# A change to a kernel

A Trainium2 kernel in Tile. Each change is traced through the code before it is run; then its result is given, and at the end why.

## The inputs

From the reference program:

~~~python
D_MODEL = 1024
BATCH = 1
SEQ = 1024
DEPTH = 1
D_MIX = D_MODEL
D_SSM = D_MIX // 2
SSM_GROUP = 16
N_SSM_GROUPS = D_SSM // SSM_GROUP
SSM_STATE = 64
N_DIR = 2
D_FOURIER = D_MIX - D_SSM
N_FOURIER_HEADS = 4
FOURIER_HEAD_DIM = D_FOURIER // N_FOURIER_HEADS
D_FF = 2816
CONV_WIDTH = 3
RMS_EPS = 1e-6
DT_MIN = 1e-3
DT_MAX = 1e-1
kernel_name = "hymba_style_s5_fnet_convffn_encoder"
_drawn_inputs = setup_inputs
def setup_inputs(seed: int = 0) -> dict:
    key = jax.random.key(seed)
    ks = jax.random.split(key, 24)
    f32 = jnp.float32
    G, P, H = N_SSM_GROUPS, SSM_STATE, SSM_GROUP
    def nrm(k, shape, scale):
        return jax.random.normal(k, shape, f32) * scale
    x = jax.random.normal(ks[0], (BATCH, SEQ, D_MODEL), f32)
    g_mix = 1.0 + nrm(ks[1], (DEPTH, D_MODEL), 0.02)
    w_in = nrm(ks[2], (DEPTH, D_MODEL, D_MIX), D_MODEL ** -0.5)
    ssm_lam_re = -0.5 * jnp.exp(nrm(ks[3], (DEPTH, N_DIR, G, P), 0.05))
    n_idx = jnp.arange(P, dtype=f32)
    ssm_lam_im = math.pi * n_idx + nrm(ks[4], (DEPTH, N_DIR, G, P), 0.01)
    ssm_log_dt = jax.random.uniform(ks[5], (DEPTH, N_DIR, G), f32,
                                    math.log(DT_MIN), math.log(DT_MAX))
    b_scale = (2.0 * H) ** -0.5
    ssm_b_re = nrm(ks[6], (DEPTH, N_DIR, G, P, H), b_scale)
    ssm_b_im = nrm(ks[7], (DEPTH, N_DIR, G, P, H), b_scale)
    c_scale = P ** -0.5
    ssm_c_re = nrm(ks[8], (DEPTH, N_DIR, G, H, P), c_scale)
    ssm_c_im = nrm(ks[9], (DEPTH, N_DIR, G, H, P), c_scale)
    ssm_d = nrm(ks[10], (DEPTH, D_SSM), 1.0)
    w_glu = nrm(ks[11], (DEPTH, D_SSM, D_SSM), D_SSM ** -0.5)
    b_glu = nrm(ks[12], (DEPTH, D_SSM), 0.02)
    w_fourier = nrm(ks[13], (DEPTH, N_FOURIER_HEADS, FOURIER_HEAD_DIM, FOURIER_HEAD_DIM),
                    FOURIER_HEAD_DIM ** -0.5)
    w_out = nrm(ks[14], (DEPTH, D_MIX, D_MODEL), D_MIX ** -0.5)
    g_ffn = 1.0 + nrm(ks[15], (DEPTH, D_MODEL), 0.02)
    w_up = nrm(ks[16], (DEPTH, D_MODEL, 2 * D_FF), D_MODEL ** -0.5)
    conv_w = nrm(ks[17], (DEPTH, CONV_WIDTH, 2 * D_FF), CONV_WIDTH ** -0.5)
    conv_b = nrm(ks[18], (DEPTH, 2 * D_FF), 0.02)
    w_down = nrm(ks[19], (DEPTH, D_FF, D_MODEL), D_FF ** -0.5)
    g_final = 1.0 + nrm(ks[20], (D_MODEL,), 0.02)
    return {
        "x": x, "g_mix": g_mix, "w_in": w_in,
        "ssm_lam_re": ssm_lam_re, "ssm_lam_im": ssm_lam_im, "ssm_log_dt": ssm_log_dt,
        "ssm_b_re": ssm_b_re, "ssm_b_im": ssm_b_im, "ssm_c_re": ssm_c_re, "ssm_c_im": ssm_c_im,
        "ssm_d": ssm_d, "w_glu": w_glu, "b_glu": b_glu, "w_fourier": w_fourier,
        "w_out": w_out, "g_ffn": g_ffn, "w_up": w_up, "conv_w": conv_w, "conv_b": conv_b,
        "w_down": w_down, "g_final": g_final,
    }
def setup_inputs(seed=0):
    import zlib
    import numpy as np
    out = dict(_drawn_inputs(seed))
    spreads = {}
    factors = {'g_mix': 4.707,
     'ssm_lam_re': 8.0,
     'b_glu': 8.0,
     'g_ffn': 4.033,
     'conv_b': 4.046,
     'g_final': 2.95}
    for name, (base, spread) in spreads.items():
        noise = np.random.default_rng([zlib.crc32(name.encode()), seed]).standard_normal(out[name].shape)
        drawn = base * np.exp(spread * noise) if base else spread * noise
        out[name] = __import__('jax').numpy.asarray(drawn.astype(out[name].dtype))
    for name, factor in factors.items():
        out[name] = (out[name] * factor).astype(out[name].dtype)
    return out
~~~

## The kernel

This version passes the check below. Parts that the changes do not touch are left out, as marked.

~~~python
import math
from contextlib import ExitStack
import numpy as np
import concourse.bass as bass
import concourse.tile as tile
from concourse import mybir
from concourse.masks import make_identity
from concourse._compat import with_exitstack
F32 = mybir.dt.float32
F32R = mybir.dt.float32r
I32 = mybir.dt.int32
BF16 = mybir.dt.bfloat16
AF = mybir.ActivationFunctionType
ALU = mybir.AluOpType
PSUM = bass.MemoryType.PSUM
DRAM = bass.MemoryType.DRAM
P = 128
L = 1024
D = 1024
NS = 8
NCH = 128
D_FF = 2816
NFF = D_FF // P
G = 32
EPS = 1e-6
MAGIC = 12582912.0
LA = 4
NBM = 3
NTM = 2
NWP = 5
NSPLIT = 9
NTAB = 1026
NT4 = 9
MODE = "x"
ON = {
    "V":
        "cb01 cb11 cb23 cb32 cb33 pa00 pa01 pa10 pa100 pa101 pa11 pa110 pa120 pa121 pa130 pa131 pa140 pa141 pa151 pa20 "
        "pa21 pa30 pa40 pa41 pa51 pa60 pa61 pa70 pa71 pa81 pa91 pb00 pb110 pb121 pb130 pb140 pb141 pb150 pb151 pb20 "
        "pb30 pb41 pb50 pb60 pb70 pb71 pb80 pb90 ph4 ra10 ra101 ra11 ra130 ra140 ra150 ra21 ra31 ra40 ra41 ra51 ra60 "
        "ra61 ra71 ra81 ta10 ta11 ta140 ta150 ta20 ta21 ta31 ta80 tc00 tc110 tc120 tc130 tc131 tc50 tc61 tc81 td100 "
        "td11 td111 td131 td141 td151 td21 td30 td40 td50 td60 td61 td70 td80 td90 tw00 tw10 tw11 tw150 tw40 tw51 tw70 "
        "tw71 tw81 vv10 vv20 win00 win31 win40 win70 wo100 wo102 wo103 wo110 wo113 xa11 xa110 xa111 xa120 xa130 xa140 "
        "xa150 xa151 xa50 xa51 xa61 xa70 xa71 xa80 xa91 xm00 xm01 xm10 xm101 xm11 xm111 xm121 xm141 xm20 xm21 xm30 xm31 "
        "xm40 xm41 xm50 xm51 xm60 xm61 xm71 xm81 yl01 yl30 zl00 zl10 zl11 zl20 zl21 zl31 ",
    "G":
        "cb03 cb12 cb13 cb22 cb31 pa150 pa50 pa80 pa90 pb01 pb10 pb111 pb120 pb31 pb40 pb81 pb91 ph2 ra00 ra01 ra100 "
        "ra110 ra111 ra120 ra151 ra20 ra50 ra70 ta01 ta100 ta101 ta110 ta111 ta120 ta121 ta131 ta141 ta151 ta30 ta40 "
        "ta41 ta50 ta51 ta60 ta61 ta70 ta71 ta81 ta91 tc10 tc101 tc11 tc111 tc121 tc140 tc141 tc150 tc20 tc30 tc40 tc41 "
        "tc60 tc70 tc71 tc80 tc91 td00 td01 td10 td101 td110 td120 td121 td130 td140 td150 td20 td41 td51 td91 tw01 "
        "tw100 tw101 tw110 tw111 tw120 tw121 tw130 tw131 tw140 tw141 tw151 tw20 tw21 tw30 tw31 tw60 tw61 tw80 tw91 vv00 "
        "vv01 vv21 win10 win11 win20 win41 win51 win60 win71 wo101 xa00 xa01 xa10 xa100 xa101 xa121 xa131 xa141 xa20 "
        "xa30 xa31 xa41 xa60 xa81 xa90 xm100 xm110 xm120 xm130 xm131 xm140 xm150 xm151 xm70 xm91 yl00 yl10 yl11 yl20 "
        "yl31 zl01 zl30 ",
    "AV":
        "ns2 ",
    "FG":
        "ns5 ",
}
OPT = {key: eng for eng, keys in ON.items() for key in keys.split()}
SEQ = (
    "LG N:0 LX:1 LX:2 LX:3 LW:0 LX:4 LX:5 PR LX:6 N:1 N:2 PO N:3 LX:7 LW:1 N:4 IF N:5 N:6 PH PT:4 U:0:0 PW N:7 PT:2 "
    "GS RC CR GO ME RB P:0 U:1:0 OM:3 U:0:1 P:2 OM:1 LU:0 I:0 OM:0 T:0 U:1:1 P:1 P:3 I:1 P:4 I:2 T:1 U:3 S:0 O:0 "
    "T:3 S:1 U:2 T:2 LU:1 OM:2 T:4 P:5 I:3 T:5 I:4 S:2 O:1 P:6 S:3 OM:5 OM:4 I:5 T:6 VI:2 OM:6 S:4 T:7 O:2 O:3 VI:0 "
    "P:7 VI:3 P:8 FA:0 S:5 I:6 VI:1 O:4 P:9 S:6 LU:2 I:7 OM:7 P:10 O:5 S:7 T:8 F FB:0 FC:0 I:8 I:9 P:11 T:9 O:6 "
    "FA:1 FB:1 FC:1 S:8 OM:9 FA:2 LU:3 T:10 FB:2 O:7 OM:8 FA:3 HL:1 HL:0 T:11 HL:7 FC:2 P:12 T:12 FB:3 I:10 O:8 "
    "HL:4 OM:10 T:13 I:12 S:9 HL:6 I:11 FC:3 P:13 S:11 O:9 P:14 HL:2 WL:0 S:10 OM:11 OM:15 WB:0:1 WL:1 I:14 P:15 "
    "HL:3 T:14 I:13 OM:12 HL:5 T:15 O:10 S:12 S:13 I:15 O:11 OM:13 S:14 WB:0:5 S:15 WB:1:5 WB:0:0 ZS:2 ZS:1 WB:0:4 "
    "O:12 OM:14 O:13 O:14 WB:0:7 O:15 WB:1:4 WB:0:6 ZS:0 ZS:3 WB:0:3 WB:0:2 WB:1:3 WB:1:7 WB:1:2 WB:1:0 WB:1:1 "
    "WB:1:6 "
)
def bc(ap, axis, n):
    ap = ap.unsqueeze(axis)
    shape = list(ap.shape)
    shape[axis] = n
    return ap.broadcast_to(shape)
@with_exitstack
def encoder_block(
    ctx: ExitStack,
    tc: tile.TileContext,
    x, g_mix, w_in, lam_re, lam_im, log_dt, b_re, b_im, c_re, c_im,
    d_skip, w_glu, b_glu, w_four, w_out, g_ffn, w_up, conv_w, conv_b,
    w_down, g_final, hdft, dtab, alt, dmask, out,
    dbg=None,
):
    nc = tc.nc
    V, A, PE, GP = nc.vector, nc.scalar, nc.tensor, nc.gpsimd
    ps = ctx.enter_context(tc.tile_pool(name="ps", bufs=4, space=PSUM))
    dram = ctx.enter_context(tc.tile_pool(name="dram", bufs=1, space=DRAM))
    const = ctx.enter_context(tc.tile_pool(name="const", bufs=1))
    outer = ctx.enter_context(tc.tile_pool(name="outer", bufs=1))
    big_ = tc.tile_pool(name="big", bufs=1, side="right")
    big = big_.__enter__()
    def opt(key, default):
        v = OPT.get(key, default)
        return {"V": V, "G": GP}.get(v, v) if isinstance(v, str) else v
    chain = {}
    last_mm = [None]
    def bank(name):
        return ps.tile([P, 512], F32, name=name, tag="bank_a")
    def bank2(name):
        return ps.tile([P, 512], F32, name=name, tag="bank_b")
    def after(ins, prev):
        tc.add_manual_dep(
            ins.ins, prev.ins.name,
            mybir.DependencyInfo(mybir.DependencyClass.NoSync, mybir.DependencyReason.DATA),
            reason="issue order",
        )
    def mm(o, lhsT, rhs, start, stop, key=None, skip=False):
        i = PE.matmul(o, lhsT, rhs, start=start, stop=stop, skip_group_check=skip)
        last_mm[0] = i
        if key is not None:
            if key in chain:
                after(i, chain[key])
            chain[key] = i
        return i
    def t4(name, dt=F32, shape=(P, 1024)):
        return outer.tile(list(shape), dt, name=name, tag="t4", bufs=NT4)
    ident = const.tile([P, P], F32, name="ident")
    make_identity(nc, ident)
    def gbc(src, t, prev=None):
        i = nc.sync.dma_start(t, src.partition_broadcast(P))
        if prev is not None:
            after(i, prev)
        return t
    def split(dst_hi, dst_lo, src, eng=V):
        A.activation(dst_hi, src, AF.Copy)
        return eng.tensor_sub(dst_lo, src, dst_hi.bitcast(F32))
    st_chain = []
    def st_load(i):
        if st_chain:
            after(i, st_chain[-1])
        st_chain.append(i)
    def load_split(src, a, name, w=None, eng=V, g=None, geng=None):
        st = outer.tile([P, 512], F32, name=name + "_st", tag="st", bufs=5)
        sv = st.rearrange("p (a b) -> p a b", a=a) if a > 1 else st
        st_load(nc.sync.dma_start(sv, src))
        if g is not None:
            if geng == "A":
# ... lines 139 to 142 left out
        if w is None:
            w = outer.tile([P, 2, 512], F32R, name=name, tag="wp", bufs=NWP)
        split(w[:, 0], w[:, 1], st, eng)
        return w.rearrange("p t (a b) -> p t a b", a=a) if a > 1 else w
    def load_cols(src, c0, name, eng=(V, V), g=None, geng=(None, None)):
        v = src[:, c0:c0 + P].rearrange("(k p) c -> p k c", p=P)
        return [load_split(v[:, 4 * i:4 * i + 4], 4, f"{name}_{i}", eng=eng[i],
                           g=None if g is None else g[:, 4 * i:4 * i + 4], geng=geng[i]) for i in range(2)]
    def rstd_of(ss, name, parts=0):
        v = const.tile([P, 1], F32, name=name + "_v", tag="rs_v", bufs=2)
        V.tensor_scalar(v, ss[:, 0:1], -0.5 / D, -0.5 * EPS, ALU.mult, ALU.add)
        for i in range(1, parts):
            V.tensor_scalar(v, ss[:, i:i + 1], -0.5 / D, v, ALU.mult, ALU.add)
        y = const.tile([P, 1], F32, name=name + "_y", tag="rs_y", bufs=2)
        t = const.tile([P, 1], F32, name=name + "_t", tag="rs_t", bufs=2)
        V.tensor_scalar(y.bitcast(I32), v.bitcast(I32), -0.5, float(0x5F3759DF - 0x40400000), ALU.mult, ALU.add)
        for _ in range(3):
            V.tensor_scalar(t, y, y, v, ALU.mult, ALU.mult)
            V.tensor_scalar(y, t, 1.5, y, ALU.add, ALU.mult)
        return y
    def normed(src, gb, name, alloc):
        ss = const.tile([P, 1], F32, name=name + "_ss", tag="ss", bufs=2)
        hg = alloc(name + "_hg")
        xs = alloc(name + "_xs")
        GP.tensor_mul(hg, src, gb)
        A.activation(xs, src, AF.Square, accum_out=ss)
        r = rstd_of(ss, name)
        return hg, xs, r
    def norm_transpose(src, gb, s, xh, xl, name, alloc):
        hg, xs, r = normed(src, gb, name, alloc)
        V.tensor_scalar(xs, hg, r, None, ALU.mult)
        return transposed(xs, s, xh, xl, name)
    def transposed(xs, s, xh, xl, name, dg=None):
        for hf in range(2):
            pt = bank2(f"{name}_pt{hf}")
            for k in range(4):
                xk = xs[:, (4 * hf + k) * P:(4 * hf + k + 1) * P]
                if dg is None:
                    PE.transpose(pt[:, k * P:(k + 1) * P], xk, ident)
                else:
                    PE.matmul(pt[:, k * P:(k + 1) * P], xk, dg, start=True, stop=True)
            pv = pt.rearrange("p (k t) -> p k t", k=4)
            oh = xh[:, 4 * hf:4 * hf + 4, s * P:(s + 1) * P]
            ol = xl[:, 4 * hf:4 * hf + 4, s * P:(s + 1) * P]
            A.activation(oh, pv, AF.Copy)
            last = V.tensor_sub(ol, pv, oh.bitcast(F32))
        return last
    def proj(w, xh, xl, name, ns=(0, 1), pp=None, c0=0, c1=512, banks=bank):
        if pp is None:
            pp = {n: banks(f"{name}_{n}") for n in ns}
        for k in range(8):
            for wi, xx in ((0, xh), (0, xl), (1, xh)):
                for n in ns:
                    mm(pp[n][:, c0:c1], w[k // 4][:, wi, k % 4], xx[:, k, n * 512 + c0:n * 512 + c1],
                       start=(k == 0 and wi == 0 and xx is xh), stop=(k == 7 and wi == 1))
        return pp
    xv = x[0].rearrange("(c s) d -> s c d", s=NS)
    ov = out.rearrange("o (c s) d -> (o s) c d", s=NS)
    s5 = tc.tile_pool(name="s5", bufs=1)
    sp = s5.__enter__()
    def q(name, shape=(P, G), dt=F32, tag="q", bufs=13):
        return sp.tile(list(shape), dt, name=name, tag=tag, bufs=bufs)
    def keep(name, shape=(P, G), dt=F32):
        return sp.tile(list(shape), dt, name=name)
    NG = 2
    NB = G // NG
    W = 130
    xh = big.tile([P, 8, L], F32R, name="xh", tag="x32", bufs=2)
    xl = big.tile([P, 8, L], F32R, name="xl", tag="x32", bufs=2)
    xrs = [t4(f"xr{s}") for s in range(NS)]
    nc.sync.dma_start(xrs[0], xv[0])
    gm = t4("gm") if MODE == "x" else None
    prow = outer.tile([G, 512], F32, name="prow", tag="st", bufs=5).rearrange("g (a n) -> g a n", a=4)
    if MODE == "w":
# ... lines 217 to 221 left out
    def norm1(s):
        xr = xrs[s]
        ss = const.tile([P, 1], F32, name=f"n1_{s}_ss", tag="ss", bufs=2)
        junk = q(f"n1_{s}_sq", (P, 2 + 2 * NG * W), tag="so", bufs=1).bitcast(BF16)[:, 0:D]
        A.activation(junk, xr, AF.Square, accum_out=ss)
# ... lines 227 to 248 left out
                {"V": V, "G": GP}[e].tensor_scalar(xr[:, sl], xr[:, sl], r, None, ALU.mult)
# ... lines 250 to 253 left out
    def load_win(ct):
        win[ct] = load_cols(w_in[0], ct * P, f"win{ct}",
                            [opt(f"win{ct}{i}", GP if ct in (1, 2, 3) else V) for i in range(2)],
                            gt_mix[0], [opt(f"gw{ct}{i}", GP if ct < 2 else "A") for i in range(2)])
    def params():
        V.tensor_copy(prow[:, 2].rearrange("g (d p) -> g d p", d=2), bc(ldt, 2, 64))
        pp = bank2("pp")
        if MODE == "w":
            PE.transpose(pp[:, 3 * G:3 * G + 8], prow[0:8, 3], ident[:8, :8])
        for i in range(3):
            PE.transpose(pp[:, i * G:(i + 1) * G], prow[:, i], ident[:G, :G])
        if MODE == "w":
            gt_mix[0] = cw[:, 180:188]
            A.activation(gt_mix[0], pp[:, 3 * G:3 * G + 8], AF.Copy)
        V.tensor_copy(prm.rearrange("p a g -> p (a g)"), pp[:, :3 * G])
    def load_g():
        if MODE == "x":
            gbc(g_mix[0], gm)
    def load_x(s):
        nc.sync.dma_start(xrs[s], xv[s])
# ... lines 274 to 280 left out
    def pair(a):
        return a.rearrange("p (b g) -> p b g", g=NG)
    gst = keep("gst", (P, 8, NB, 3, NG))
    pst = keep("pst", (P, 8, NB, 3, NG))
    def part(a, i):
        return a[:, :, :, i]
    def grp(a):
        return a.rearrange("p s (b g) -> p s b g", g=NG)
    def place(dst, src, fwd):
        for i in range(2):
            for half, r in ((slice(0, 64), fwd), (slice(64, 128), not fwd)):
                A.activation(part(dst, i)[half], grp(src[i][half, ::-1] if r else src[i][half]), AF.Copy)
    def exp_acc(z, name):
        zc = q(name + "_zc")
# ... lines 295 to 310 left out
    def cmul(eng, outr, outi, ar, ai, br_, bi_, ta, tb):
        eng.tensor_mul(ta, ar, br_)
        eng.tensor_mul(tb, ai, bi_)
        eng.tensor_sub(outr, ta, tb)
        eng.tensor_mul(ta, ar, bi_)
        eng.tensor_mul(tb, ai, br_)
        eng.tensor_add(outi, ta, tb)
    def csq(c, s_, name):
        a, b, c2, s2 = (q(f"{name}_{k}") for k in "abcs")
        V.tensor_sub(a, c, s_)
        V.tensor_add(b, c, s_)
        V.scalar_tensor_tensor(s2, c, 2.0, s_, ALU.mult, ALU.mult)
        V.tensor_mul(c2, a, b)
        return c2, s2
# ... lines 325 to 365 left out
    def powers():
        for n in (1, 2, 4):
            cmul(V, pwr[:, n:2 * n], pwi[:, n:2 * n], pwr[:, 0:n], pwi[:, 0:n],
                 bc(pwr[:, n - 1], 1, n), bc(pwi[:, n - 1], 1, n), ta[:, :n], tb[:, :n])
# ... lines 370 to 434 left out
    def in_factors():
        fr, fi = prv["fr"], prv["fi"]
        gt = q("gt", (P, 4, 8, G), tag="tm", bufs=NTM)
        gr_, gi_ = gt[:, 0], gt[:, 1]
        for o, f in ((gr_, fr), (gi_, fi)):
            V.tensor_copy(o[:, 0], f)
        cmul(V, gr_[:, 1:8], gi_[:, 1:8], pwr[:, 0:7], pwi[:, 0:7], bc(fr, 1, 7), bc(fi, 1, 7), gt[:, 2, 0:7], gt[:, 3, 0:7])
        place(gst, (gr_, gi_), True)
        A.activation(part(gst, 2), part(gst, 0), AF.Copy)
    def out_factors():
        ec, ecn = prv["ec"], prv["ecn"]
        pt_ = q("pt", (P, 4, 8, G), tag="tm", bufs=NTM)
        cmul(V, pt_[:, 0], pt_[:, 1], pwr, pwi, bc(ec, 1, 8), bc(ecn, 1, 8), pt_[:, 2], pt_[:, 3])
        place(pst, (pt_[:, 0], pt_[:, 1]), False)
        A.activation(part(pst, 2), part(pst, 0), AF.Copy)
# ... lines 450 to 454 left out
    def zeros():
        nc.sync.dma_start(dmk[96:128], dmask)
        for t in (scd, scr, cbr, cbi):
            GP.memset(t, 0.0)
    cw = const.tile([P, 188], F32, name="cw")
    rawb = keep("rawb", (P, NB, 2, NG, 16))
    rawc = keep("rawc", (P, NB, 2, NG, 16))
    def raw_b():
        for i, src in enumerate((b_re, b_im)):
            rt = outer.tile([P, 512], F32, name=f"rawb{i}_st", tag="st", bufs=5)
            for d in range(2):
                nc.sync.dma_start(rt[d * 64:(d + 1) * 64].rearrange("p (g h) -> p g h", g=G),
                                  src[0, d].rearrange("g p h -> p g h"))
            A.activation(rawb[:, :, i].rearrange("p b g h -> p b (g h)"), rt.rearrange("p (b n) -> p b n", b=NB), AF.Copy)
    def raw_c():
        for i, src in enumerate((c_re, c_im)):
            rt = outer.tile([P, 512], F32, name=f"rawc{i}_st", tag="st", bufs=5)
            rv = rt.rearrange("p (c d n) -> p c d n", c=4, d=2)
            for d in range(2):
                nc.sync.dma_start(rv[:, :, d], src[0, d].rearrange("(c g) h n -> (g h) c n", c=4))
            pb = bank2(f"praw{i}")
            for c in range(4):
                PE.transpose(pb[:, c * P:(c + 1) * P], rv[:, c].rearrange("p d n -> p (d n)"), ident)
            A.activation(rawc[:, :, i].rearrange("p b g h -> p b (g h)"), pb.rearrange("p (b n) -> p b n", b=NB),
                         AF.Copy, scale=(-1.0 if i else 1.0))
    def rows():
        crow = outer.tile([48, 4, P], F32, name="crow", tag="st", bufs=5)
        for k in range(3):
            nc.sync.dma_start(crow[0:NFF * 2, k], conv_w[0, k].rearrange("(j p) -> j p", p=P))
        nc.sync.dma_start(crow[0:NFF * 2, 3], conv_b[0].rearrange("(j p) -> j p", p=P))
        brow = outer.tile([4, 512], F32, name="brow", tag="st", bufs=5)[:, 0:P]
        nc.sync.dma_start(brow, b_glu[0].rearrange("(j p) -> j p", p=P))
        pc = bank2("pc")
        for k in range(4):
            PE.transpose(pc[:, k * 44:(k + 1) * 44], crow[0:44, k], ident[:44, :44])
        PE.transpose(pc[:, 176:180], brow, ident[:4, :4])
        V.tensor_copy(cw[:, :180], pc[:, :180])
    def w_in_tile(ct, ns=(0, 1)):
        if ct not in win:
            load_win(ct)
        return proj(win[ct], xh, xl, f"pin{ct}", ns)
    udr = dram.tile([512, NS, NCH], F32, name="udr")
    vts = [None] * 4
    uts, uhs, udone = {}, {}, set()
    def w_in_u(ct, n=None, h=None):
        ns = (0, 1) if n is None else (n,)
        if h is None:
            pa = w_in_tile(ct, ns)
        else:
            if ct not in win:
                load_win(ct)
            uhs[ct, n] = pa = proj(win[ct], xh, xl, f"pin{ct}", ns, uhs.get((ct, n)), 256 * h, 256 * (h + 1))
            if (ct, n) not in udone:
                udone.add((ct, n))
                return
        if ct not in uts:
            uts[ct] = t4(f"ut{ct}")
        for n in ns:
            A.activation(uts[ct][:, n * 512:(n + 1) * 512], pa[n], AF.Copy)
        if 1 in ns:
            nc.sync.dma_start(udr[ct * P:(ct + 1) * P].rearrange("a s c -> a (s c)"), uts[ct])
    def w_in_v(h):
        pa = w_in_tile(4 + h)
        vts[h] = t4(f"vt{h}")
        for n in range(2):
            A.activation(vts[h][:, n * 512:(n + 1) * 512], pa[n], AF.Copy)
    class Batch:
        pass
    bs = [Batch() for _ in range(NB)]
    cts = [Batch() for _ in range(4)]
    def load_u(ct):
        u = sp.tile([P, 8, NCH], F32, name=f"u{ct}", tag="u", bufs=2)
        for s in range(NS):
            nc.sync.dma_start(
                u[s * 16:(s + 1) * 16],
                udr[ct * P:(ct + 1) * P, s].rearrange("(g h) c -> h g c", h=16),
            )
        cts[ct].u = u
    def t2(name):
        return q(name, (P, 2 * NG * P), tag="t2", bufs=2)
    def prep_ct(ct):
        for dst, i in ((cbr, 0), (cbi, 1)):
            for d in range(2):
                hs = slice(64 * d, 64 * d + 64)
                A.activation(
                    dst[hs, :, d].rearrange("p (b g) h -> p b g h", g=NG),
                    rawc[hs, 4 * ct:4 * ct + 4, i], AF.Copy)
        cts[ct].kf = q(f"kf{ct}", (P, 8, 16), tag="kf", bufs=1)
        cts[ct].kb = q(f"kb{ct}", (P, 8, 16), tag="kb", bufs=1)
    def slots(a, b, swap=0):
        return bc(a[:, :, b, swap:swap + 2].rearrange("p s i g -> p (i g) s"), 3, 16)
    def heads(a, b):
        return bc(a[:, b].rearrange("p i g h -> p (i g) h"), 2, 8)
    def prep(b):
# ... lines 549 to 552 left out
        for i, op in ((0, ALU.subtract), (1, ALU.add)):
            m = t2(f"b{b}_{i}").rearrange("p (n s h) -> p n s h", n=2 * NG, s=8)
            opt(f"pb{b}{i}", V).tensor_mul(m, slots(gst, b, i), heads(rawb, b))
            opt(f"pa{b}{i}", V).tensor_tensor(bt[:, i], m[:, 0:NG], m[:, NG:2 * NG], op)
        c.bm = q(f"bm{b}", (P, 2, NG, P), tag="bm", bufs=NBM)
        pt = bank2(f"pbm{b}")
        btv = bt.rearrange("p i g s h -> p (i g) (s h)")
        for n in range(2 * NG):
            PE.transpose(pt[:, n * P:(n + 1) * P], btv[:, n], ident)
        A.activation(c.bm.rearrange("p i g n -> p (i g n)"), pt, AF.Copy)
        pk = bank2(f"pk{b}")
        for g in range(NG):
            for i, cc in ((0, cbr), (1, cbi)):
# ... lines 566 to 572 left out
    def toeplitz(ct):
# ... lines 574 to 582 left out
        kd = dram.tile([240, P], F32, name=f"kd{ct}")
# ... lines 584 to 589 left out
    def tables(b):
        c = bs[b]
        c.wt = q(f"wt{b}", (P, 2, NG, 8, 16), tag="wt", bufs=2)
        for i, op in ((0, ALU.subtract), (1, ALU.add)):
            m = q(f"w{b}_{i}", (P, 2 * NG, 4, 16), tag="t3", bufs=1)
            opt(f"tw{b}{i}", GP).tensor_mul(m, bc(w1t[:, b].rearrange("p i g n -> p (i g) n"), 2, 4),
                                            bc(w2t[:, b, i:i + 2].rearrange("p i g n -> p (i g) n"), 3, 16))
            opt(f"ta{b}{i}", GP).tensor_tensor(c.wt[:, i, :, 4:8], m[:, 0:NG], m[:, NG:2 * NG], op)
            wf = c.wt[:, i].rearrange("p g j n -> p g (j n)")
            A.activation(wf[:, :, 0:64], wf[:, :, 127:63:-1], AF.Copy, scale=(-1.0 if i else 1.0))
    def out_matrix(b):
        c = bs[b]
        c.cm = q(f"cm{b}", (P, 2, NG, 8, 16), tag="cm", bufs=3)
        for i in range(2):
            m = q(f"c{b}_{i}", (P, 2 * NG, 8, 16), tag="t3", bufs=1)
            opt(f"tc{b}{i}", GP).tensor_mul(m, slots(pst, b, i), heads(rawc, b))
            if i == 0:
                opt(f"td{b}{i}", GP).tensor_add(c.cm[:, 0], m[:, 0:NG], m[:, NG:2 * NG])
            else:
                opt(f"td{b}{i}", GP).tensor_sub(c.cm[:, 1], m[:, NG:2 * NG], m[:, 0:NG])
    def inputs(b):
        c, ct, sb = bs[b], b // 4, b % 4
        c.ps = pst_ = bank2(f"ps{b}")
        for i in range(2):
            for g in range(NG):
                n = i * NG + g
                c.s_last = PE.matmul(pst_[:, n * P:(n + 1) * P], c.bm[:, i, g], cts[ct].u[:, NG * sb + g],
                                     start=True, stop=True)
    def states(b):
        c = bs[b]
# ... lines 620 to 623 left out
        for i in range(2):
            m = t2(f"r{b}_{i}").rearrange("p (i g c) -> p i g c", i=2, g=NG)
            V.tensor_mul(m, sv, wv if i == 0 else wv[:, ::-1])
            if i == 0:
# ... lines 628 to 641 left out
        for i, op in ((0, ALU.subtract), (1, ALU.add)):
            m = t2(f"x{b}_{i}").rearrange("p (i g c) -> p i g c", i=2, g=NG)
            opt(f"xm{b}{i}", V).tensor_mul(m, xs, wv if i == 0 else wv[:, ::-1])
            opt(f"xa{b}{i}", V).tensor_tensor(c.yy[:, i], m[:, 0], m[:, 1], op)
    def outputs(b):
# ... lines 647 to 649 left out
        ys = cts[ct].ys
        py = bank2(f"py{b}")
        for g in range(NG):
            o = py[:, g * P:(g + 1) * P]
            m = mm(o, cts[ct].u[:, NG * sb + g], cts[ct].tm[:, :, NG * sb + g], start=True, stop=False, key=f"py{b}")
            for i in range(2):
                mm(o, c.yy[:, i, g], c.cm[:, i, g].rearrange("p t h -> p (t h)"),
# ... lines 657 to 661 left out
    def gelu_out(ct):
        z = t4(f"z{ct}")
        for hf in range(2):
            pt = bank2(f"pyt{ct}_{hf}")
            for t in range(4):
                PE.transpose(pt[:, t * P:(t + 1) * P], cts[ct].ys[:, 4 * hf + t].rearrange("p g h -> p (g h)"), ident)
            A.activation(z[:, hf * 512:(hf + 1) * 512], pt, AF.Gelu_apprx_tanh)
        cts[ct].z = z
    fo = Batch()
    cbs = {}
    four_end = [None]
    a256 = const.tile([P, 4], F32, name="a256")
    def four_tables():
        fo.fw = fw = big.tile([P, 8192], F32R, name="fw", tag="x32", bufs=2)
        fo.yf = big.tile([P, 4, 2, L], F32R, name="yf", tag="x32", bufs=2)
        NT = 2 * 2 * NTAB
# ... lines 678 to 681 left out
        for c in range(9):
            n = min(512, NT - 512 * c)
            ft = outer.tile([P, 512], F32, name=f"ft{c}", tag="st", bufs=5)
            i = nc.sync.dma_start(ft[:, :n], dtab[:, 512 * c:512 * c + n])
            if c == 0:
                after(i, last_mm[0])
            st_load(i)
            A.activation(fw[:, 512 * c:512 * c + n], ft[:, :n], AF.Copy)
        ft = outer.tile([P, 512], F32, name="ft9", tag="st", bufs=5)
        st_load(nc.sync.dma_start(ft[0:1, :258], alt))
        A.activation(altr, ft[0:1, :258], AF.Copy)
        hd = t4("hd", shape=(P, 2, 128))
        nc.sync.dma_start(hd, hdft)
        wf = t4("wf", shape=(P, 4, 128))
        nc.sync.dma_start(wf, w_four[0].rearrange("h c d -> c h d"))
        m12 = t4("m12", shape=(P, 2, 4, 128))
        for i in range(2):
            pm = bank(f"pm{i}")
            PE.matmul(pm, hd[:, i], wf.rearrange("p h d -> p (h d)"), start=True, stop=True)
            A.activation(m12[:, i].rearrange("p h d -> p (h d)"), pm, AF.Copy)
        fo.tab, fo.pq, fo.p256, fo.altr, fo.m12 = tab, pq, p256, altr, m12
    def four_fold(h):
        v = vts[h].rearrange("p (s c) -> p s c", s=NS)
        vv = t4(f"vv{h}", shape=(P, 2, 8, 64))
        ve, vo = vv[:, 0], vv[:, 1]
        for o, op in ((ve, ALU.add), (vo, ALU.subtract)):
            eng = opt(f"vv{h}{0 if o is ve else 1}", V if o is ve else GP)
            eng.tensor_tensor(o[:, 1:8], v[:, 1:8, 0:64], v[:, 7:0:-1, 127:63:-1], op)
            eng.tensor_tensor(o[:, 0, 1:64], v[:, 0, 1:64], v[:, 0, 127:64:-1], op)
        cb = t4(f"cb{h}", shape=(P, 4, 8, 32))
        for qq, (o, op) in enumerate(((ve, ALU.add), (ve, ALU.subtract), (vo, ALU.subtract), (vo, ALU.add))):
            eng = opt(f"cb{h}{qq}", V if qq % 2 else GP)
            eng.tensor_tensor(cb[:, qq, 1:8], o[:, 1:8, 0:32], o[:, 7:0:-1, 63:31:-1], op)
# ... lines 715 to 721 left out
    def four_rows(h):
        m12, pq, p256 = fo.m12, fo.pq, fo.p256
        cb = cbs[h]
        for half in range(2):
            pb = bank(f"pq{h}_{half}")
            pbv = pb.rearrange("p (q a d) -> p q a d", q=2, a=2)
            for q2 in range(2):
                for a in range(2):
                    PE.matmul(
                        pbv[:, q2, a],
                        cb[:, 2 * half + q2, 4 * a:4 * a + 4].rearrange("p s c -> p (s c)"),
                        m12[:, half, h], start=True, stop=True)
            split(pq[:, 0, 2 * half:2 * half + 2], pq[:, 1, 2 * half:2 * half + 2], pbv)
        pr = bank(f"p256_{h}")
        PE.matmul(pr[0:1, 0:128], a256[:, h:h + 1], m12[:, 0, h], start=True, stop=True)
        split(p256[:, 0, h], p256[:, 1, h], pr[0:1, 0:128])
    def four_cols(h):
        tab, pq, p256, altr, yf = fo.tab, fo.pq, fo.p256, fo.altr, fo.yf
        y = t4(f"yfs{h}", shape=(P, NS, NCH))
        for par in range(2):
            col = (0, 514)[par]
            ne = (258, 256)[par]
            pe_ = bank(f"pe{h}_{par}")
            po_ = bank(f"po{h}_{par}")
            qe, qo = (0, 2) if par == 0 else (1, 3)
            for dst, qq, c0, n in ((po_, qo, col + ne, 256), (pe_, qe, col, ne)):
                first = True
                for a in range(2):
                    for pi, ti in ((0, 0), (0, 1), (1, 0)):
                        last = a == 1 and pi == 1 and not (par == 0 and dst is pe_)
                        mm(dst[:, :n], pq[:, pi, qq, a], tab[:, ti, a, c0:c0 + n], start=first, stop=last)
                        first = False
                if par == 0 and dst is pe_:
                    mm(dst[:, :n], p256[:, 0, h], altr, start=False, stop=False)
                    mm(dst[:, :n], p256[:, 1, h], altr, start=False, stop=True)
            yl = y[:, par::2, 0:64]
            A.activation(yl, po_[:, :256].rearrange("p (s c) -> p s c", s=4), AF.Copy)
# ... lines 759 to 767 left out
        for i in range(2):
            sl = slice(i * 512, (i + 1) * 512)
            four_end[0] = split(yf[:, h, 0, sl], yf[:, h, 1, sl], yv[:, sl], opt(f"yl{h}{i}", GP))
    def zsplit(ct):
        if not hasattr(fo, "zf"):
            fo.zf = big.tile([P, 4, 2, L], F32R, name="zf", tag="x32", bufs=2)
        for i in range(2):
            sl = slice(i * 512, (i + 1) * 512)
            r = split(fo.zf[:, ct, 0, sl], fo.zf[:, ct, 1, sl], cts[ct].z[:, sl], opt(f"zl{ct}{i}", GP if ct < 3 else V))
        prv["s5_end"] = r
    hs_, h_dma = [None] * NS, [None] * NS
    def load_h(s):
        hs_[s] = t4(f"h{s}")
        h_dma[s] = nc.sync.dma_start(hs_[s], xv[s])
        after(h_dma[s], four_end[0])
    def w_out_block(part, n, k, dst=None):
        r0 = part * 512 + k * P
        return load_split(w_out[0][r0:r0 + P, n * 512:(n + 1) * 512], 1, f"wo{part}_{n}_{k}", dst,
                          opt(f"wo{part}{n}{k}", V))
    def w_out_rows(yk, wo, s, n):
        po = bank(f"pwo_{n}_{s}")
        first = True
        for k in range(4):
            for yi, wi in ((0, 0), (0, 1), (1, 0)):
                i = mm(po, yk(k, yi, s), wo[k][:, wi], start=first,
                       stop=(k == 3 and yi == 1))
                if first:
                    after(i, h_dma[s])
                first = False
        hv = hs_[s][:, n * 512:(n + 1) * 512]
        V.tensor_add(hv, hv, po)
    def yf_k(k, i, s):
        return fo.yf[:, k, i, s * P:(s + 1) * P]
    wob = {}
    def w_out_load(n):
        wob[n] = [w_out_block(1, n, k) for k in range(4)]
    def w_out_bottom(n, s):
        w_out_rows(yf_k, wob[n], s, n)
# ... lines 806 to 812 left out
    }
    for tok in SEQ.split():
        name, *arg = tok.split(":")
        acts[name](*[int(v) for v in arg])
    s5_end = prv["s5_end"]
    zf = fo.zf
    s5.__exit__(None, None, None)
    x16_ = tc.tile_pool(name="x16", bufs=1)
    x16 = x16_.__enter__()
    def raw(name):
        return x16.tile([P, 512], F32, name=name, tag="ra", bufs=3)
    fp_ = tc.tile_pool(name="fp", bufs=1)
    fp = fp_.__enter__()
    def wd_tile(name):
        return fp.tile([P, 2, 512], F32R, name=name, tag="wd", bufs=3)
    def cv_tile(name):
        return fp.tile([P, L], F32, name=name, tag="cv", bufs=2)
    gf = gbc(g_ffn[0], t4("gf"), s5_end)
    wg = [load_split(w_glu[0][k * P:(k + 1) * P], 1, f"wg{k}") for k in range(4)]
    T2 = x16.tile([P, 2, 4, 512], F32R, name="t2o")
    yss = [x16.tile([P, 4, 2, 512], F32R, name="ys0", tag="t4o"),
           fp.tile([P, 4, 2, 512], F32R, name="ys1")]
    for n in range(2):
        ns_ = slice(n * 512, (n + 1) * 512)
        for m in range(4):
            pg = bank(f"pg{m}_{n}")
            first = True
            for k in range(4):
                for wi, zi in ((0, 0), (0, 1), (1, 0)):
                    mm(pg, wg[k][:, wi, m * P:(m + 1) * P], zf[:, k, zi, ns_],
                       start=first, stop=(k == 3 and wi == 1))
                    first = False
            sg = cv_tile(f"sg{m}_{n}")
            sgm, zs = sg[:, 0:512], sg[:, 512:1024]
            A.activation(sgm, pg, AF.Sigmoid, bias=cw[:, 176 + m:177 + m])
            V.tensor_add(zs, zf[:, m, 0, ns_].bitcast(F32), zf[:, m, 1, ns_].bitcast(F32))
            V.tensor_mul(sgm, sgm, zs)
            split(yss[n][:, m, 0], yss[n][:, m, 1], sgm)
    def ys_k(k, i, s):
        return yss[s // 4][:, k, i, (s % 4) * P:(s % 4 + 1) * P]
    wo = [[w_out_block(0, n, k, wd_tile(f"wot{n}_{k}") if n and k else None) for k in range(4)] for n in range(2)]
    xa = big.tile([P, 2, 2, 4, 512], F32R, name="xa", tag="x32", bufs=2)
    xb = big.tile([P, 2, 2, 4, 512], F32R, name="xb", tag="x32", bufs=2)
    B11, B21, B22, T3 = xa[:, 0], xa[:, 1], xb[:, 0], xb[:, 1]
    T4 = x16.tile([P, 2, 4, 512], F32R, name="t4o", tag="t4o")
    T1 = x16.tile([P, 2, 4, 512], F32R, name="t1o")
    hdr = dram.tile([NS, P, L], F32, name="hdr")
    def raw4(name):
        t = t4(name).rearrange("p (i k t) -> p i k t", i=2, k=4)
        return t[:, 0], t[:, 1]
    def columns(s):
        xs = cv_tile(f"n2_{s}_xs")
        ss = const.tile([P, 2], F32, name=f"n2_{s}_ss", tag="ss2", bufs=2)
        for n in range(2):
            w_out_rows(ys_k, wo[n], s, n)
            sl = slice(n * 512, (n + 1) * 512)
            A.activation(xs[:, sl], hs_[s][:, sl], AF.Square, accum_out=ss[:, n:n + 1])
        r = rstd_of(ss, f"n2_{s}", 2)
        nc.sync.dma_start(hdr[s], hs_[s])
        pv = []
        for hf in range(2):
            sl = slice(hf * 512, (hf + 1) * 512)
            V.scalar_tensor_tensor(xs[:, sl], hs_[s][:, sl], r, gf[:, sl], ALU.mult, ALU.mult)
            pt = bank2(f"n2_{s}_pt{hf}")
            for k in range(4):
                PE.transpose(pt[:, k * P:(k + 1) * P], xs[:, (4 * hf + k) * P:(4 * hf + k + 1) * P], ident)
            pv.append(pt.rearrange("p (k t) -> p k t", k=4))
        c = slice((s % 4) * P, (s % 4 + 1) * P)
        def put(dst, src, eng=V):
            return split(dst[:, 0, :, c], dst[:, 1, :, c], src, eng)
        if s < 4:
            put(B11, pv[0])
            put(B21, pv[1])
            return None
        t1, t3 = raw4(f"t13_{s}")
        t2, t4_ = raw4(f"t24_{s}")
        V.tensor_sub(t1, pv[0], B11[:, 0, :, c].bitcast(F32))
        V.tensor_sub(t1, t1, B11[:, 1, :, c].bitcast(F32))
        V.tensor_sub(t2, pv[1], t1)
        put(T2, t2)
        A.activation(t3, pv[0], AF.Copy)
        V.tensor_sub(t3, pv[1], t3)
        put(T3, t3)
        put(T1, t1, GP)
        GP.tensor_sub(t4_, B21[:, 0, :, c].bitcast(F32), t2)
        GP.tensor_add(t4_, t4_, B21[:, 1, :, c].bitcast(F32))
        put(B22, pv[1])
        return put(T4, t4_, GP)
    for s in range(NS):
        n2_end = columns(s)
    fp_.__exit__(None, None, None)
    pa_ = tc.tile_pool(name="pa", bufs=1, reuse_waits="tile")
    pa = pa_.__enter__()
    adr = [dram.tile([P, L], F32, name=f"adr{j}") for j in range(NFF)]
    def half(name):
        return pa.tile([P, 512], F32, name=name, tag="hf", bufs=6)
    def weights(j):
        blk = []
        for i, c0 in enumerate((j * P, D_FF + j * P)):
            v = w_up[0][:, c0:c0 + P].rearrange("(k p) c -> p k c", p=P)
            for kh in range(2):
                t = outer.tile([P, 512], F32, name=f"wu{j}_{i}{kh}", tag="st", bufs=5)
                st_load(nc.sync.dma_start(t.rearrange("p (k c) -> p k c", k=4), v[:, 4 * kh:4 * kh + 4]))
                blk.append(t)
        A11, A12, A21, A22 = blk
        S1, S2, S4 = (raw(f"ws{j}_{i}") for i in (1, 2, 4))
        GP.tensor_add(S1, A21, A22)
        GP.tensor_sub(S2, S1, A11)
        GP.tensor_sub(A21, A11, A21)
        GP.tensor_sub(S4, A12, S2)
        ops = []
        for i, (t, e) in enumerate(((A11, V), (S2, V), (A12, V), (A21, V), (S1, V), (A22, V), (S4, V))):
            w = outer.tile([P, 2, 512], F32R, name=f"wo{j}_{i}", tag="wp", bufs=NWP)
            split(w[:, 0], w[:, 1], t, e)
            ops.append(w.rearrange("p t (k c) -> p t k c", k=4))
        return ops
    def product(dst, w, xx, fresh, more=False):
        for k in range(4):
            for wi, xi in ((0, 0), (0, 1), (1, 0)):
                mm(dst, w[:, wi, k], xx[:, xi, k], start=(fresh and k == 0 and wi == 0 and xi == 0),
                   stop=(k == 3 and wi == 1), skip=more)
    def conv(src, ct, name):
        cv = t4(name)
        w0, w1, w2, b = (cw[:, k * 44 + ct:k * 44 + ct + 1] for k in range(4))
        A.activation(cv, src, AF.Identity, bias=b, scale=w1)
        def tap(lo, hi, at, w):
            V.scalar_tensor_tensor(cv[:, lo:hi], src[:, at:at + hi - lo], w, cv[:, lo:hi], ALU.mult, ALU.add)
        tap(128, 1024, 0, w0)
        tap(1, 128, 896, w0)
        tap(0, 896, 128, w2)
        tap(896, 1023, 1, w2)
        return cv
    def up_pair(j):
        w11, w2, w12, w3, w1, w22, w4 = weights(j)
        b1, b2, b3, b4 = bank(f"u1_{j}"), bank(f"u2_{j}"), bank2(f"u3_{j}"), bank2(f"u4_{j}")
        cg, cv = t4(f"ug{j}"), t4(f"uv{j}")
        p1, u2, p7 = half(f"p1_{j}"), half(f"u2s_{j}"), half(f"p7_{j}")
        product(b1, w11, B11, True, True)
        A.activation(p1, b1, AF.Copy)
        product(b2, w2, T2, True)
        V.tensor_add(u2, p1, b2)
        product(b1, w12, B21, False, True)
        A.activation(cg[:, 0:512], b1, AF.Copy)
        product(b3, w3, T3, True, True)
        A.activation(p7, b3, AF.Copy)
        GP.tensor_add(p7, p7, u2)
        product(b4, w1, T1, True, True)
        V.tensor_add(cv[:, 512:1024], p7, b4)
        product(b3, w22, T4, False, True)
        V.tensor_add(cv[:, 0:512], u2, b3)
        product(b4, w4, B22, False, True)
        V.tensor_add(cg[:, 512:1024], u2, b4)
        g = conv(cg, j, f"cg{j}")
        v = conv(cv, NFF + j, f"cv{j}")
        A.activation(g, g, AF.Gelu_apprx_tanh)
        V.tensor_mul(g, g, v)
        nc.sync.dma_start(adr[j], g)
    for j in range(NFF):
        up_pair(j)
    gl = gbc(g_final, t4("gl"), n2_end)
    pa_.__exit__(None, None, None)
    x16_.__exit__(None, None, None)
    big_.__exit__(None, None, None)
    pb = ctx.enter_context(tc.tile_pool(name="pb", bufs=1, reuse_waits="tile"))
    def ring(name):
        return pb.tile([P, 2, 512], F32R, name=name, tag="wr", bufs=12)
    def load_ring(src, name):
        w = ring(name)
        st = pb.tile([P, 512], F32, name=name + "_st", tag="sb", bufs=8)
        st_load(nc.sync.dma_start(st, src))
        split(w[:, 0], w[:, 1], st)
        return w
    def out_rows(s, banks):
        end = s == NS - 1
        ss2 = pb.tile([P, 4], F32, name=f"n3_{s}_s2", tag="ss2", bufs=2)
        o = pb.tile([P, L], F32, name=f"o{s}", tag="o", bufs=3)
        hv = hbs[s]
        parts = ((0, 512), (512, 768), (768, 1024)) if end else ((0, 512), (512, 1024))
        for ip, (c0, c1) in enumerate(parts):
            n, sl = c0 // 512, slice(c0, c1)
            V.tensor_add(hv[:, sl], hv[:, sl], banks[n][:, c0 - 512 * n:c1 - 512 * n])
            sq = pb.tile([P, 512], F32, name=f"n3_{s}_sq{ip}", tag="sq", bufs=2)
            A.activation(sq[:, 0:c1 - c0], hv[:, sl], AF.Square, accum_out=ss2[:, ip:ip + 1])
            if n == 0 or end:
                GP.tensor_mul(o[:, sl], hv[:, sl], gl[:, sl])
        r = rstd_of(ss2, f"n3_{s}", len(parts))
        if end:
            A.activation(o[:, 0:384], o[:, 0:384], AF.Copy, scale=r)
            nc.sync.dma_start(ov[s][:, 0:384], o[:, 0:384])
            V.tensor_scalar(o[:, 384:1024], o[:, 384:1024], r, None, ALU.mult)
            nc.scalar.dma_start(ov[s][:, 384:1024], o[:, 384:1024])
        else:
            A.activation(o[:, 0:512], o[:, 0:512], AF.Copy, scale=r)
            V.scalar_tensor_tensor(o[:, 512:1024], hv[:, 512:1024], r, gl[:, 512:1024], ALU.mult, ALU.mult)
            nc.sync.dma_start(ov[s], o)
    def down_group(half, js, acc):
        ops = []
        for j in js:
            at = load_ring(adr[j][:, half * 512:half * 512 + 512], f"at{half}_{j}")
            wd = [load_ring(w_down[0][j * P:(j + 1) * P, n * 512:(n + 1) * 512], f"wd{half}_{j}_{n}")
                  for n in range(2)]
            ops.append((j, at, wd))
        for si in range(4):
            for n in range(2):
                for j, at, wd in ops:
                    for ai, wi in ((0, 0), (0, 1), (1, 0)):
                        mm(acc[si][n], at[:, ai, si * P:(si + 1) * P], wd[n][:, wi],
                           start=(j == 0 and ai == 0 and wi == 0), stop=(j == NFF - 1 and ai == 1))
            if js[-1] == NFF - 1:
                out_rows(4 * half + si, acc[si])
    GROUPS = ((0, 1), (2, 3)) + tuple((j,) for j in range(4, 18)) + ((18, 19, 20, 21),)
    hbs = {}
    for half in range(2):
        acc = [[(bank if si < 2 else bank2)(f"pd{half}_{si}_{n}") for n in range(2)] for si in range(4)]
        for js in GROUPS:
            if js[0] in (8, 10, 12, 14):
                s = 4 * half + (js[0] - 8) // 2
                hbs[s] = t4(f"hb{s}")
                st_load(nc.sync.dma_start(hbs[s], hdr[s]))
            down_group(half, js, acc)
_INS = ['x', 'g_mix', 'w_in', 'ssm_lam_re', 'ssm_lam_im', 'ssm_log_dt', 'ssm_b_re', 'ssm_b_im', 'ssm_c_re',
        'ssm_c_im', 'ssm_d', 'w_glu', 'b_glu', 'w_fourier', 'w_out', 'g_ffn', 'w_up', 'conv_w', 'conv_b',
        'w_down', 'g_final']
_OUTS = [((1, 1024, 1024), 'float32')]
def _round12(a):
    b = np.ascontiguousarray(a, np.float32).view(np.uint32).astype(np.uint64)
    b = (b + 0x7FF + ((b >> 12) & 1)) & 0xFFFFF000
    return b.astype(np.uint32).view(np.float32)
def _constants():
    i = np.arange(128)
    ang = 2.0 * np.pi * (np.outer(i, i) % 128) / 128.0
    sc = 1.0 / math.sqrt(1024.0 * 128.0)
    hdft = np.stack([np.cos(ang) * sc, np.sin(ang) * sc], axis=1).astype(np.float32)
# ... lines 1046 to 1050 left out
    def ang_of(l_, k_):
        return 2.0 * np.pi * ((l_[..., None] * k_) % 1024) / 1024.0
# ... lines 1053 to 1063 left out
def kernel(**inputs):
# ... lines 1065 to 1072 left out
    for name, a in feeds:
        arrays[f"in_{name}_dram"] = a
        args.append(nc.dram_tensor(f"in_{name}_dram", a.shape, _mybir.dt.from_np(a.dtype), kind="ExternalInput").ap())
    for i, (shape, dtype) in enumerate(_OUTS):
        dt = _mybir.dt.from_np(_np.dtype(dtype))
        args.append(nc.dram_tensor(f"out_{i}_dram", shape, dt, kind="ExternalOutput").ap())
    with _tile.TileContext(nc, schedule_with_timeline_sim=True) as tc:
        encoder_block(tc, *args)
    r = _run(nc, [arrays], core_ids=[0])
    return r.results[0]["out_0_dram"]
~~~

## The check

Each version is built for the chip and then run in the instruction-level simulator with its race detector on. The run must end, and the outputs must be finite and agree with the reference within bounds. A version can fail by a data race, a semaphore race, a deadlock, NaN or inf, wrong values, a read of memory that it has not written, or a refusal by the build. The simulator fills memory that was never written with NaN and refuses most reads of bytes that still belong to an earlier tile. Tile gives a tile its slot at its first write; tiles of one tag take their slots in the order in which the code first writes them, while other ready work may be reordered; a deadlock over slots is found when the kernel is built. The race detector takes semaphore waits and drains, with what follows from them, as order. Queue order serves between TensorE's matmuls and transposes, except in the row-tile case below; on another engine it does not order a compute instruction's write after an earlier compute instruction's read, whatever the distance. It also counts as data races, when nothing orders them, two engines on one PSUM bank and 32-partition quadrant, reads included; two matmuls from different row tiles of one tiling mode into one bank and quadrant; and two Pool instructions in which different Q7 cores both read or both write the same 16 partitions, the cores being counted from each operand's start partition. A wait on an engine's compute instruction covers its earlier compute instructions. Most reads of SBUF or PSUM bytes last written under another tensor's name are refused, padding included.

## Change 1, to the kernel above

~~~diff
--- before.py
+++ after.py
@@ -32,6 +32,7 @@
 NTAB = 1026
 NT4 = 9
 MODE = "x"
+EARLY = {5: (0,), 6: (1,), 7: (2, 3, 4)}
 ON = {
     "V":
         "cb01 cb11 cb23 cb32 cb33 pa00 pa01 pa10 pa100 pa101 pa11 pa110 pa120 pa121 pa130 pa131 pa140 pa141 pa151 pa20 "
@@ -857,8 +858,8 @@
     T4 = x16.tile([P, 2, 4, 512], F32R, name="t4o", tag="t4o")
     T1 = x16.tile([P, 2, 4, 512], F32R, name="t1o")
     hdr = dram.tile([NS, P, L], F32, name="hdr")
-    def raw4(name):
-        t = t4(name).rearrange("p (i k t) -> p i k t", i=2, k=4)
+    def raw4(s):
+        t = hs_[s].rearrange("p (i k t) -> p i k t", i=2, k=4)
         return t[:, 0], t[:, 1]
     def columns(s):
         xs = cv_tile(f"n2_{s}_xs")
@@ -881,51 +882,46 @@
         def put(dst, src, eng=V):
             return split(dst[:, 0, :, c], dst[:, 1, :, c], src, eng)
         if s < 4:
+            r11, r21 = raw4(s)
             put(B11, pv[0])
+            A.activation(r11, pv[0], AF.Copy)
             put(B21, pv[1])
+            A.activation(r21, pv[1], AF.Copy)
             return None
-        t1, t3 = raw4(f"t13_{s}")
-        t2, t4_ = raw4(f"t24_{s}")
-        V.tensor_sub(t1, pv[0], B11[:, 0, :, c].bitcast(F32))
-        V.tensor_sub(t1, t1, B11[:, 1, :, c].bitcast(F32))
+        t1, t4_ = raw4(s - 4)
+        t2, t3 = raw4(s)
+        A.activation(t3, pv[0], AF.Copy)
+        V.tensor_sub(t1, pv[0], t1)
         V.tensor_sub(t2, pv[1], t1)
+        V.tensor_sub(t3, pv[1], t3)
+        GP.tensor_sub(t4_, t4_, t2)
+        put(B22, pv[1])
+        put(T1, t1, GP)
         put(T2, t2)
-        A.activation(t3, pv[0], AF.Copy)
-        V.tensor_sub(t3, pv[1], t3)
         put(T3, t3)
-        put(T1, t1, GP)
-        GP.tensor_sub(t4_, B21[:, 0, :, c].bitcast(F32), t2)
-        GP.tensor_add(t4_, t4_, B21[:, 1, :, c].bitcast(F32))
-        put(B22, pv[1])
         return put(T4, t4_, GP)
-    for s in range(NS):
-        n2_end = columns(s)
-    fp_.__exit__(None, None, None)
-    pa_ = tc.tile_pool(name="pa", bufs=1, reuse_waits="tile")
-    pa = pa_.__enter__()
     adr = [dram.tile([P, L], F32, name=f"adr{j}") for j in range(NFF)]
     def half(name):
-        return pa.tile([P, 512], F32, name=name, tag="hf", bufs=6)
-    def weights(j):
-        blk = []
-        for i, c0 in enumerate((j * P, D_FF + j * P)):
-            v = w_up[0][:, c0:c0 + P].rearrange("(k p) c -> p k c", p=P)
-            for kh in range(2):
-                t = outer.tile([P, 512], F32, name=f"wu{j}_{i}{kh}", tag="st", bufs=5)
-                st_load(nc.sync.dma_start(t.rearrange("p (k c) -> p k c", k=4), v[:, 4 * kh:4 * kh + 4]))
-                blk.append(t)
-        A11, A12, A21, A22 = blk
+        return pa.tile([P, 512], F32, name=name, tag="hf", bufs=4)
+    def weight_block(j, i, kh, name):
+        c0 = i * D_FF + j * P
+        t = outer.tile([P, 512], F32, name=name, tag="st", bufs=5)
+        st_load(nc.sync.dma_start(t.rearrange("p (k c) -> p k c", k=4),
+                                  w_up[0][:, c0:c0 + P].rearrange("(k p) c -> p k c", p=P)[:, 4 * kh:4 * kh + 4]))
+        return t
+    def operand(t, name, e=V):
+        w = outer.tile([P, 2, 512], F32R, name=name, tag="wp", bufs=NWP)
+        split(w[:, 0], w[:, 1], t, e)
+        return w.rearrange("p t (k c) -> p t k c", k=4)
+    def weights(j, early):
+        A11, A12, A21, A22 = (weight_block(j, i, kh, f"wu{j}_{i}{kh}") for i in range(2) for kh in range(2))
         S1, S2, S4 = (raw(f"ws{j}_{i}") for i in (1, 2, 4))
         GP.tensor_add(S1, A21, A22)
         GP.tensor_sub(S2, S1, A11)
         GP.tensor_sub(A21, A11, A21)
         GP.tensor_sub(S4, A12, S2)
-        ops = []
-        for i, (t, e) in enumerate(((A11, V), (S2, V), (A12, V), (A21, V), (S1, V), (A22, V), (S4, V))):
-            w = outer.tile([P, 2, 512], F32R, name=f"wo{j}_{i}", tag="wp", bufs=NWP)
-            split(w[:, 0], w[:, 1], t, e)
-            ops.append(w.rearrange("p t (k c) -> p t k c", k=4))
-        return ops
+        return [None if early and i in (0, 2) else operand(t, f"wo{j}_{i}")
+                for i, t in enumerate((A11, S2, A12, A21, S1, A22, S4))]
     def product(dst, w, xx, fresh, more=False):
         for k in range(4):
             for wi, xi in ((0, 0), (0, 1), (1, 0)):
@@ -942,17 +938,29 @@
         tap(0, 896, 128, w2)
         tap(896, 1023, 1, w2)
         return cv
-    def up_pair(j):
-        w11, w2, w12, w3, w1, w22, w4 = weights(j)
-        b1, b2, b3, b4 = bank(f"u1_{j}"), bank(f"u2_{j}"), bank2(f"u3_{j}"), bank2(f"u4_{j}")
-        cg, cv = t4(f"ug{j}"), t4(f"uv{j}")
-        p1, u2, p7 = half(f"p1_{j}"), half(f"u2s_{j}"), half(f"p7_{j}")
+    done = {}
+    def first_half(j, w11, w12):
+        b1 = bank(f"u1_{j}")
+        cg = t4(f"ug{j}")
         product(b1, w11, B11, True, True)
-        A.activation(p1, b1, AF.Copy)
-        product(b2, w2, T2, True)
-        V.tensor_add(u2, p1, b2)
+        A.activation(cg[:, 512:1024], b1, AF.Copy)
+        yield cg
         product(b1, w12, B21, False, True)
         A.activation(cg[:, 0:512], b1, AF.Copy)
+    def early_pair(j):
+        w11, w12 = (operand(weight_block(j, 0, kh, f"we{j}_{kh}"), f"we{j}_{kh}_o") for kh in range(2))
+        done[j], = first_half(j, w11, w12)
+    def up_pair(j):
+        w11, w2, w12, w3, w1, w22, w4 = weights(j, j in done)
+        b2, b3, b4 = bank(f"u2_{j}"), bank2(f"u3_{j}"), bank2(f"u4_{j}")
+        cv = t4(f"uv{j}")
+        u2, p7 = half(f"u2s_{j}"), half(f"p7_{j}")
+        fh = iter(()) if j in done else first_half(j, w11, w12)
+        cg = done[j] if j in done else next(fh)
+        product(b2, w2, T2, True)
+        V.tensor_add(u2, cg[:, 512:1024], b2)
+        for _ in fh:
+            pass
         product(b3, w3, T3, True, True)
         A.activation(p7, b3, AF.Copy)
         GP.tensor_add(p7, p7, u2)
@@ -967,6 +975,13 @@
         A.activation(g, g, AF.Gelu_apprx_tanh)
         V.tensor_mul(g, g, v)
         nc.sync.dma_start(adr[j], g)
+    for s in range(NS):
+        n2_end = columns(s)
+        for j in EARLY.get(s, ()):
+            early_pair(j)
+    fp_.__exit__(None, None, None)
+    pa_ = tc.tile_pool(name="pa", bufs=1, reuse_waits="tile")
+    pa = pa_.__enter__()
     for j in range(NFF):
         up_pair(j)
     gl = gbc(g_final, t4("gl"), n2_end)
~~~

### Trace

1. The diff, hunk by hunk.
- Hunk 1 adds `EARLY = {5: (0,), 6: (1,), 7: (2, 3, 4)}`.
- Hunk 2: `raw4(s)` now views `hs_[s]` (tag `t4`, 9 slots) instead of allocating a tile.
- Hunk 3: `columns` keeps fp32 copies of `pv` in `hs_[0..3]` and forms `t1..t4_` in `hs_`. Tag `hf` goes from 6 to 4 slots. `weights` is split into `weight_block` (tag `st`, 5) and `operand` (tag `wp`, 5). The `columns` loop and the `pa` pool move down.
- Hunk 4 adds `first_half` (tag `bank_a`, 4 banks; `cg` in `t4`) and `early_pair`. `p1` moves into `cg[:, 512:1024]`.
- Hunk 5: the `columns` loop calls `early_pair(j)` after s = 5, 6, 7.

2. Values in `columns`. For s < 4, `r11 = pv[0]` and `r21 = pv[1]`. For s ≥ 4:
- `t1 = pv[0] - r11`, formerly `pv[0] - B11hi - B11lo`.
- `t2 = pv[1] - t1` and `t3 = pv[1] - pv[0]`, as before.
- `t4_ = r21 - t2`, formerly `B21hi - t2 + B21lo`.

These agree up to rounding. The view `(P, 4, 128)` matches `pv`. ScalarE and VectorE read PSUM with one PSUM input each, and GpSimd touches SBUF only.

3. Do the overwrites of `hs_[s]` destroy the residual? `nc.sync.dma_start(hdr[s], hs_[s])`, the squares and the `scalar_tensor_tensor` reads all come earlier in `columns(s)`. The new writes go to the same tile, so Tile tracks the write after read, including the DMA's completion. The residual is later reloaded from `hdr[s]`. The bytes of `t1` and `t4_` are written under the name `h{s-4}` by `columns(s-4)`, and `t3` and `t2` are written before they are read. ScalarE and VectorE on one `pt` bank are serialised by Tile's bank tracking.

4. The generator. `done[j], = first_half(...)` unpacks by running the generator to its end, one yield, so both products are traced. In `up_pair`, `half` is the function until the later `for half in range(2)` rebinds it, and `pa` is bound before the first call. For a late j, `V.tensor_add(u2, cg[:, 512:1024], b2)` reads the copy of `p1` before `V.tensor_add(cg[:, 512:1024], u2, b4)` overwrites it. The second product accumulates into `b1` with `start=False`; `b1` keeps its own bank between the products, so its written-bits stay set. `B11` and `B21` are complete after s = 3.

5. Tag `t4` during `columns`, 9 slots. Live at entry: `h0..h7` and `gf`, which is 9. `h0` is now released after `columns(4)`, `h1` and `h5` after `columns(5)`, and so on.
- After `columns(5)`: `h0, h4, h1, h5` free, and `ug0` takes one.
- After `columns(6)`: two more free, and `ug1` takes one.
- After `columns(7)`: everything including `gf` is free; `ug2..ug4` make five held.

No wait here is unsatisfiable.

6. Tag `t4` in `up_pair(0)`. Held: `ug0..ug4`, five. `uv0` makes six. `conv` allocates `cg0` (seven), after which `ug0` is released, then `cv0`. The peak is at most eight of nine. For late j: `ug`, `uv`, `cg`, `cv`, four. The write order in code is `ug`, `uv`, `cg`, `cv`, consistent with the dependencies.

7. Tag `wp`, 5 slots, in `columns`. `wo` is built with `wd_tile(...) if n and k else None`. So `wo[0][0..3]` and `wo[1][0]` go through `w = outer.tile([P, 2, 512], F32R, name=name, tag="wp", bufs=NWP)`: five tiles, all five slots. The other three use tag `wd`. Every `columns(s)` runs `w_out_rows(ys_k, wo[n], s, n)` for both n, so the five stay live until the matmuls of `columns(7)`. In the passing code the next `wp` tile came after the loop. Now `early_pair(0)`, traced after `columns(5)`, allocates `we0_0_o` and `we0_1_o` in `wp`. Neither gets a slot before `w_out_rows(.., 7, 0)` finishes.

8. Is that a delay or a cycle? Other ready work may be reordered, so it is a cycle only if `columns(6)` or `columns(7)` depends on something the early pair blocks. The candidates are the shared tags and the manual edges.
- Tag `st`: `we0_0, we0_1, we1_0, we1_1` take four of five. `columns` allocates no `st` tile, and the `st_load` chain does not include the `hdr` stores.
- Tag `t4`: `columns` no longer allocates one.
- Tag `bank_b`: the early pair does not use it.
- Tag `bank_a`: `b1 = bank(f"u1_{j}")` and `po = bank(f"pwo_{n}_{s}")` share it.

9. Following `bank_a`. The order of first writes in code is `pwo_0_5`, `pwo_1_5`, `u1_0`, `pwo_0_6`, `pwo_1_6`, `u1_1`, `pwo_0_7`, `pwo_1_7`, `u1_2`. Tiles of one tag are first written in that order, so `pwo_0_6` cannot be written before `u1_0`. The chain closes:
- The first write of `u1_0` is `mm(dst, w[:, wi, k], xx[:, xi, k], ...)` with `w = w11 = we0_0_o`.
- `we0_0_o` is written by `split(w[:, 0], w[:, 1], t, e)` and needs a `wp` slot.
- A slot frees only when one of `wo[0][0..3]` or `wo[1][0]` is released, after the matmuls into `pwo_0_7` or `pwo_1_7`.
- Those banks, and `pwo_0_6` before them, are first written after `u1_0`.

Free banks in `bank_a` do not help, since the order binds and not the count.

10. Could the count in step 7 be off? `NWP = 5`, and the condition `n and k` is false for n = 0 (four tiles) and for n = 1, k = 0 (one tile). The three `wd` tiles match `bufs=3`, so both constants fit eight tiles live at once. Lines 139 to 142 of `load_split` are left out; they sit under `g is not None`, and `w_out_block` passes no `g`. The `wg` tiles, four in `wp`, are released after the gate matmuls and add no slot.

11. Remaining places. Tag `hf` holds `u2` and `p7` per j, so four slots suffice and `pa` shrinks by 2 × 2 KiB per partition. In `weights` with `early`, `A11` and `A12` are still loaded for the GpSimd sums, and five operands are split; `None` for `w11` and `w12` is never used, because `fh = iter(())`. The removed GpSimd reads of `B21` and VectorE reads of `B11` take no needed wait with them, as the matmuls carry their own dependencies on those tiles.

12. Weighing. The arithmetic, operand rules and `t4` budget close. The cycle through `wp` and the first-write order of `bank_a` does not depend on timing: `u1_0` needs a `wp` slot that only later `bank_a` tiles can free. It should be met at `early_pair(0)`, while the kernel is built, before any simulation. The forecast is a deadlock over slots.

Verdict before the run: it deadlocks (chance of passing: 5 in 100).

### Result

The version deadlocked.

~~~text
DeadlockException: Deadlock detected!
Tile we0_0_o_3791 (needed by I-3792, InstActivation from kernel.py::127) is waiting for a slot of tag 'wp' of pool 'outer' (bufs=5); all of that tag's slots are held by wo0_0_0_3328, wo0_0_1_3333, wo0_0_2_3338, wo0_0_3_3343, wo0_1_0_3348.
Tile we2_1_4014 (needed by I-4015, InstDMACopy from kernel.py::909) is waiting for a slot of tag 'st' of pool 'outer' (bufs=5); all of that tag's slots are held by we0_0_3789, we0_1_3794, we1_0_3899, we1_1_3904, we2_0_4009.
If the tiles on a line above must be live at the same time, raise bufs= for their tag or give some of them another tag.
  line 1094, in kernel: with _tile.TileContext(nc, schedule_with_timeline_sim=True) as tc:
~~~

## Trying a fix

Steps 7 and 9 found it: `we0_0_o_3791` waits on `wp`, whose five slots hold `wo0_0_0` to `wo0_1_0`. The `st` line, `we2_1_4014` behind five `we` tiles, follows from it. Early operands need a tag free before `columns(7)`; freed `t4` slots have their size.

~~~diff
--- before.py
+++ after.py
@@ -910,6 +910,7 @@
                                   w_up[0][:, c0:c0 + P].rearrange("(k p) c -> p k c", p=P)[:, 4 * kh:4 * kh + 4]))
         return t
-    def operand(t, name, e=V):
-        w = outer.tile([P, 2, 512], F32R, name=name, tag="wp", bufs=NWP)
+    def operand(t, name, e=V, w=None):
+        if w is None:
+            w = outer.tile([P, 2, 512], F32R, name=name, tag="wp", bufs=NWP)
         split(w[:, 0], w[:, 1], t, e)
         return w.rearrange("p t (k c) -> p t k c", k=4)
@@ -949,5 +950,6 @@
         A.activation(cg[:, 0:512], b1, AF.Copy)
     def early_pair(j):
-        w11, w12 = (operand(weight_block(j, 0, kh, f"we{j}_{kh}"), f"we{j}_{kh}_o") for kh in range(2))
+        w11, w12 = (operand(weight_block(j, 0, kh, f"we{j}_{kh}"), f"we{j}_{kh}_o",
+                            w=t4(f"we{j}_{kh}_o", F32R, (P, 2, 512))) for kh in range(2))
         done[j], = first_half(j, w11, w12)
     def up_pair(j):
~~~

`columns` takes no `t4` tile, and four slots are free after `columns(5)`: two operands and `ug0` take three. Each pair's operands precede its `ug` tile and are released by its two products, so even with `ug0` to `ug4` held the order closes within nine slots. `u1_0` no longer waits on `wp`, and SBUF does not grow. The risk is a later fault hidden by this one, in the reordered pools or the shared `bank_a` order. Chance of passing: 87 in 100.

The patched version passed the check.

The pass confirms that `t4` has room for the early operands beside `ug0` to `ug4`, and that no second fault was hidden. The patch cures the fault and keeps all five early pairs; it was not run on a chip. It gives up `t4` slots: with five `ug` tiles held, four remain for the last pair's operands and the first `t4` tiles of `up_pair(0)`. Raising `NWP` is another place to mend, at 4 KiB per partition per slot, untested for space.

## Why change 1 failed

Tile first-writes tiles of one tag in code order, so free banks do not let a later trip's `pwo` tile pass `u1_0`. A wait for a slot that only that later trip releases is then a cycle, not a delay. In the original kernel the next `wp` tile came after the whole `columns` loop, so its wait pointed only backward.

On a chip. The build stops while the instructions are being ordered, so no program exists and nothing reaches a chip.

The trace in hindsight. The forecast was right. Step 7 found the full tag, as the message confirms; step 9 closed the cycle through `bank_a`, which the message does not name.

Step 7 is false in "Neither gets a slot before `w_out_rows(.., 7, 0)` finishes": `wo[0][0]` has its last reader there in the three k = 0 matmuls of twelve. The cycle stands.

Step 8 counted the `st` tiles of two early pairs only; the message shows the third pair taking the fifth slot and waiting for another.

The pass of the patched version, early pairs included, bears out steps 2, 3 and 4 in the simulator. The `t4` counts of steps 5 and 6 describe the version before the patch, with no operands in that tag; the tag served with the operands added.

To carry over. When work is hoisted into the middle of a loop, count the slots of each tag it allocates against tiles that later trips still read. If a tag is full, check whether the hoisted work, behind that wait, also first-writes a tag those trips need, since code order within that tag then turns the wait into a cycle.
